# A change to a kernel

A Trainium2 kernel in Tile. Each change is traced through the code before it is run; then its result is given, and at the end why.

## The inputs

From the reference program:

~~~python
D_MODEL = 4096
BATCH = 1
SEQ = 128
DEPTH = 1
DEC_BATCH = 1
DEC_SEQ = 256
PAST_LEN = 128
GRID_W = 64
MIX_WIDTH = D_MODEL
RET_DK = 256
RET_DV = 256
RET_HEADS = D_MODEL // 512
RET_WIDTH = RET_HEADS * RET_DV
GDN_DK = 128
GDN_DV = 128
GDN_HEADS = D_MODEL // 256
GDN_WIDTH = GDN_HEADS * GDN_DV
CONV_K = 5
CHUNK = 64
ROPE_BASE = 10000.0
EPS = 1e-6
PROJ_SIZES = (RET_HEADS * RET_DK, RET_HEADS * RET_DK, RET_WIDTH, RET_WIDTH,
              GDN_HEADS * GDN_DK * 2 + GDN_WIDTH, GDN_WIDTH,
              GDN_HEADS, GDN_HEADS, GDN_HEADS, GDN_HEADS)
PROJ_DIM = sum(PROJ_SIZES)
kernel_name = "hybrid_retention_gdn_diffusion_step"
_first_inputs = setup_inputs
_narrow_inputs = setup_inputs
~~~

The reference program's inputs, by name, type and shape:

~~~text
x_prompt: float32 [1, 128, 4096]
x_sample: float32 [1, 256, 4096]
state_ret_fwd: float32 [1, 1, 8, 256, 256]
state_ret_bwd: float32 [1, 1, 8, 256, 256]
state_gdn_fwd: float32 [1, 1, 16, 128, 128]
state_gdn_bwd: float32 [1, 1, 16, 128, 128]
c: float32 [1, 4096]
c_ctx: float32 [4096]
w_ada: float32 [1, 4096, 12288]
b_ada: float32 [1, 12288]
norm_w: float32 [1, 4096]
w_in: float32 [1, 4096, 16448]
ret_decay_fwd: float32 [1, 8]
ret_decay_bwd: float32 [1, 8]
conv_w: float32 [1, 5, 6144]
gdn_a_log_fwd: float32 [1, 16]
gdn_a_log_bwd: float32 [1, 16]
gdn_dt_bias_fwd: float32 [1, 16]
gdn_dt_bias_bwd: float32 [1, 16]
gdn_norm_w: float32 [1, 128]
w_out: float32 [1, 4096, 4096]
final_norm_w: float32 [4096]
~~~

## The kernel

This version passes the check below. Parts that the changes do not touch are left out, as marked.

~~~python
from contextlib import ExitStack
import concourse.bass as bass
import concourse.tile as tile
from concourse import mybir
from concourse._compat import with_exitstack
F32 = mybir.dt.float32
F32R = mybir.dt.float32r
AF = mybir.ActivationFunctionType
ALU = mybir.AluOpType
AX = mybir.AxisListType
PSUM = bass.MemoryType.PSUM
DRAM = bass.MemoryType.DRAM
D = 4096
NK = 32
T = 384
EPS = 1e-6
NEG = -1e30
C_ID, C_TF, C_TB, C_NF, C_NB, C_ONE, C_SEL = 0, 128, 256, 384, 512, 640, 768
C_N = 770
R_ROPE, R_D, R_T = 0, 512, 896
R_N = 902
SEGS = ((0, 128), (128, 384))
SIZES = (2, 2, 2, 2, 4, 4, 4, 4, 4, 4)
LENT = (9, 13, 17, 21)
FIRST = (0, 1, 2, 3) + LENT
STAGES = (tuple((g, 0, 2) for g in FIRST),
          tuple((g, 2, 4) for g in FIRST),
          tuple((g, 4, 6) for g in FIRST),
          tuple((g, 6, 8) for g in FIRST) + ((25, 0, 8), (29, 0, 8)),
          tuple((g, 8, 12) for g in (0, 1) + LENT) + ((28, 0, 8),),
          ((0, 12, 16), (1, 12, 16), (20, 0, 16), (16, 0, 8)),
          ((0, 16, 20), (1, 16, 20), (8, 0, 20), (12, 0, 8)),
          ((0, 20, 24), (1, 20, 24), (24, 0, 24)),
          ((0, 24, 28), (1, 24, 28), (15, 0, 24)))
TAIL = 8
ADA_RING = 5
RAW_LIVE = 8
SLOT = 1000.0
PRE = 5
RING = 5
RAW_RING = 4
PACE = 1.4
CG = 166e3
CR = 45e3
COST = {"gates": 35e3, "gdn": CG, "ret": CR}
FMIN = 0.5
FLOOR = 600.0
GATE = 1500
FMAX = 1.0
MARGIN = 1200.0
MIN_SLOT = 500.0
AHEAD = 5
LAST = 10
XLEAD = 4
LEAD = 3
GATE_W = 384
GATE_END = 10
WAIT1 = 5000
WAIT2 = 8000
@with_exitstack
def hybrid_step(ctx: ExitStack, tc: tile.TileContext, x_prompt, x_sample, state_ret_fwd, state_ret_bwd,
                state_gdn_fwd, state_gdn_bwd, c, c_ctx, w_ada, b_ada, norm_w, w_in, ret_decay_fwd,
                ret_decay_bwd, conv_w, gdn_a_log_fwd, gdn_a_log_bwd, gdn_dt_bias_fwd, gdn_dt_bias_bwd,
                gdn_norm_w, w_out, final_norm_w, consts, rconsts, y_prompt, y_sample, new_ret_fwd,
                new_ret_bwd, new_gdn_fwd, new_gdn_bwd):
    nc = tc.nc
    V, A, G, PE, SP = nc.vector, nc.scalar, nc.gpsimd, nc.tensor, nc.sync
    ctx.enter_context(tc.manual_schedule())
    x_unit = [x_prompt[0], x_sample[0, 0:128], x_sample[0, 128:256]]
    y_unit = [y_prompt[0], y_sample[0, 0:128], y_sample[0, 128:256]]
    w_ada, w_in, w_out = w_ada[0], w_in[0], w_out[0]
    s_ret = (state_ret_fwd[0, 0], state_ret_bwd[0, 0])
    s_gdn = (state_gdn_fwd[0, 0], state_gdn_bwd[0, 0])
    n_ret = (new_ret_fwd[0, 0], new_ret_bwd[0, 0])
    n_gdn = (new_gdn_fwd[0, 0], new_gdn_bwd[0, 0])
    const = ctx.enter_context(tc.tile_pool(name="const", bufs=1))
    upool = ctx.enter_context(tc.tile_pool(name="upool", bufs=1))
    wpool = ctx.enter_context(tc.tile_pool(name="wpool", bufs=2))
    dpool = ctx.enter_context(tc.tile_pool(name="dpool", bufs=1, space=DRAM))
    ps_main = ctx.enter_context(tc.tile_pool(name="ps_main", bufs=1, space=PSUM))
    uh, ul = [None] * (NK // 2), [None] * (NK // 2)
    def pair(part, m, dtype=F32R):
        return upool.tile([128, 2, T], dtype, tag=f"{part}{m}", name=f"{part}{m}")
    def high(k):
        return uh[k // 2][:, k % 2]
    def low(k):
        return ul[k // 2][:, k % 2]
    ident = const.tile([128, 128], F32, name="ident")
    half_c = const.tile([128, 2, 12], F32, name="half_c")
    ones = const.tile([128, 32], F32, name="ones")
    cst = const.tile([128, 2 * NK + 32], F32, name="cst")
    mid_ctx = ExitStack()
    mid = mid_ctx.enter_context(tc.tile_pool(name="mid", bufs=1))
    rawp = mid_ctx.enter_context(tc.tile_pool(name="rawp", bufs=1))
    neg = mid.tile([128, 2, 128], F32, name="neg")
    cw = mid.tile([128, 240], F32, name="cw")
    gnw = mid.tile([128, 1], F32, name="gnw")
    rcon = mid.tile([128, R_N], F32, name="rcon")
    gt_beta = mid.tile([128, 2, 16, 3], F32, name="gt_beta")
    gt_ngc = mid.tile([128, 2, 16, 3], F32, name="gt_ngc")
    gt_eg = mid.tile([128, 2, 16, 3], F32, name="gt_eg")
    gt_neg = mid.tile([128, 2, 16, 3], F32, name="gt_neg")
    gt_egt = mid.tile([128, 2, 16, 3], F32, name="gt_egt")
    gt_ket = mid.tile([128, 2, 16, 3], F32, name="gt_ket")
    lgam = mid.tile([128, 2, 8], F32, name="lgam")
    rq_dec = mid.tile([128, 2, 2, 8], F32, name="rq_dec")
    rk_dec = mid.tile([128, 2, 8], F32, name="rk_dec")
    G.memset(ones, 1.0)
    G.memset(half_c[:, 0], -0.5)
    G.memset(half_c[:, 1], 0.5)
    def power(out, x, plus):
        n = 1
        for v in x.shape[1:]:
            n *= v
        e = half_c[:, plus, 0:n]
        if len(x.shape) == 3:
            e = e.rearrange("p (a b) -> p a b", a=x.shape[1])
        elif len(x.shape) == 4:
            e = e.rearrange("p (a b c) -> p a b c", a=x.shape[1], b=x.shape[2])
        G.tensor_tensor(out, x, e, op=ALU.pow)
    d_part = dpool.tile([32, 128, 4 * T], F32, name="d_part")
    d_gc = dpool.tile([96, 128], F32, name="d_gc")
    d_m = [dpool.tile([48, 1024], F32, name=f"d_m{i}") for i in range(2)]
    d_x = [dpool.tile([48, 1024], F32, name=f"d_x{i}") for i in range(2)]
    d_mix = [dpool.tile([128, T], F32, name=f"d_mix{i}") for i in range(NK)]
    d_gate = dpool.tile([2, D], F32, name="d_gate")
    bg_list = []
    urgent = []
    clock = {"next": 0.0, "now": 0.0}
    left, due = {}, {}
    def pace(tag, ns):
        base = -ns if ns and ns < 0 else (SLOT if ns is None else max(MIN_SLOT, PACE * ns))
        if tag[0] not in COST:
            return base
        left[tag] = left.get(tag, COST[tag[0]]) - base
        if ns and ns < 0:
            return base
        kind, p = tag
        rem, end = max(left[tag], base), tag
        if kind != "gdn" and p < 7:
            rem, end = rem + COST["gdn"], ("gdn", p + 1)
        return max(FLOOR, base * min(FMAX, max(FMIN, (due[end] - clock["now"] - MARGIN) / rem)))
    def bg_step():
        while urgent:
            try:
                return pace(("urgent", 0), next(urgent[0]))
            except StopIteration:
                urgent.pop(0)
        while bg_list:
            tag, job = bg_list[0]
            try:
                return pace(tag, next(job))
            except StopIteration:
                bg_list.pop(0)
        return SLOT
    def bg_drain(tag=None):
        while bg_list and (tag is None or any(t == tag for t, _ in bg_list)):
            bg_step()
    def slot(ns):
        clock["now"] += ns
        clock["next"] -= ns
        if clock["next"] <= 0:
            clock["next"] = max(clock["next"], -SLOT) + bg_step()
    oc = {}
    def load_piece(src, chunks, k0, nk, ring=None):
        shape = [128, nk, len(chunks), chunks[0][1]]
        if ring:
            raw = ring(shape)
        else:
            raw = wpool.tile(shape, F32, tag="raw", name="raw", bufs=RAW_RING)
        for i, (c0, cn) in enumerate(chunks):
            SP.dma_start(out=raw[:, :, i, :],
                         in_=src[k0 * 128:(k0 + nk) * 128, c0:c0 + cn].rearrange("(k p) n -> p k n", p=128))
        return raw
    later = []
    def split_tile(raw, shape, place=None):
        if place:
            h, lo = place
        else:
            h = wpool.tile(shape, F32R, tag="wh", name="wh", bufs=RING)
            lo = wpool.tile(shape, F32R, tag="wl", name="wl", bufs=RING)
        A.copy(h, raw)
        V.tensor_tensor(lo, raw, h.bitcast(F32), op=ALU.subtract)
        if later:
            later.pop(0)()
        return h, lo
    class Gemm:
        slots = 1920.0
        def __init__(self, kind, src, chunks, ks, done, pre=None, rows=None):
            self.kind, self.src, self.chunks, self.done, self.pre = kind, src, chunks, done, pre
            self.ks = ks
            self.rows = rows or (lambda k: k)
            self.ps = self.ps_alloc = self.raw = None
            self.batch, self.lend = 2, None
            self.hold = []
            self.pieces = [(self, i) for i in range(len(ks))]
        def prepare(self, i):
            if i % 2 == 0:
                self.raw = load_piece(self.src, self.chunks, self.rows(self.ks[i]), min(2, len(self.ks) - i))
            return split_tile(self.raw[:, i % 2], [128, 2, 256], self.lend and self.lend(i))
        def compute(self, i, hl):
            if self.ps is None:
                if self.ps_alloc:
                    self.ps = [self.ps_alloc(n) for n in range(3)]
                else:
                    if self.kind == "T":
                        while urgent:
                            bg_step()
                    shape, m = ([128, T], 4) if self.kind == "T" else ([128, 512], 3)
                    self.ps = [ps_main.tile(shape, F32, tag=f"mm{n}", name=f"mm{n}") for n in range(m)]
            if self.pre and i + PRE >= len(self.ks):
                self.pre()
                self.pre = None
            self.hold.append((i, hl))
            end = len(self.ks) - 1
            if i < end and (i == 0 or i > end - self.batch):
                return 1 if self.lend and self.lend(i) else 0
            for n, ps in enumerate(self.ps):
                for m, (h, lo) in self.hold:
                    k = self.ks[m]
                    st, sp = m == 0, m == end
                    if self.kind == "T":
                        wh = h[:, n // 2, (n % 2) * 128:(n % 2) * 128 + 128]
                        wl = lo[:, n // 2, (n % 2) * 128:(n % 2) * 128 + 128]
                        PE.matmul(ps, wh, high(k), start=st, stop=False)
                        PE.matmul(ps, wh, low(k), start=False, stop=False)
                        PE.matmul(ps, wl, high(k), start=False, stop=sp)
                        slot(3 * 160)
                    else:
                        a, b = high(k)[:, n * 128:n * 128 + 128], low(k)[:, n * 128:n * 128 + 128]
                        PE.matmul(ps, a, h, start=st, stop=False)
                        PE.matmul(ps, a, lo, start=False, stop=False)
                        PE.matmul(ps, b, h, start=False, stop=sp)
                        slot(3 * 213)
                if i == end:
                    self.done(n, ps)
            n = len([m for m, _ in self.hold if m == i or not (self.lend and self.lend(m))])
            self.hold = []
            return n
    class Gates:
        slots = 0.0
        def __init__(self, done):
            self.done = done
            self.ps = None
            self.pieces = [(self, i) for i in range(0, NK, 8)]
        def prepare(self, i):
            raw = load_piece(w_in, [(16384, 64)], i, 8)
            return split_tile(raw[:, :, 0], [128, 8, 64])
        def compute(self, i, hl):
            h, lo = hl
            if self.ps is None:
                self.ps = ps_main.tile([64, T], F32, tag="mm3", name="gps")
            for j in range(8):
                k = i + j
                PE.matmul(self.ps, h[:, j], high(k), start=(k == 0), stop=False)
                PE.matmul(self.ps, h[:, j], low(k), start=False, stop=False)
                PE.matmul(self.ps, lo[:, j], high(k), start=False, stop=(k == NK - 1))
            if i + 8 == NK:
                self.done(self.ps)
            return 1
    class Ada:
        slots = 450.0
        def __init__(self, c0, width, ps_alloc, done, ring):
            self.c0, self.width, self.ps_alloc, self.done, self.ring = c0, width, ps_alloc, done, ring
            self.ps = None
            self.pieces = [(self, i) for i in range(0, width // 256 * NK, 4)]
        def prepare(self, i):
            return load_piece(w_ada, [(self.c0 + 256 * (i // NK), 256)], i % NK, 4, self.ring)
        def compute(self, i, raw):
            if self.ps is None:
                self.ps = self.ps_alloc()
            cs = slice(256 * (i // NK), 256 * (i // NK) + 256)
            for q in range(4):
                k = i % NK + q
                PE.matmul(self.ps[32 * q:32 * q + 32, cs], cst[:, 2 * k:2 * k + 32], raw[:, q, 0],
                          start=(k < 4), stop=(k >= NK - 4), tile_position=(0, 32 * q))
            slot(450)
            if i + 4 == self.width // 256 * NK:
                self.done(self.ps)
            return 1
    class GateSum:
        slots = 0.0
        def __init__(self, c0, width):
            self.c0, self.width = c0, width
            self.pieces = [(self, i) for i in range(0, NK, 2)]
        def prepare(self, i):
            raw = load_piece(w_ada, [(2 * D + self.c0, self.width)], i, 2)
            if i == 0:
                tag = (lambda v: f"ga{v}") if oc else (lambda v: "gsb")
                self.acc = [(oc["sb"] if oc else mx).tile([128, T], F32, tag=tag(v), name="gacc", bufs=2)
                            for v in range(2)]
            def add(q):
                for v, acc in enumerate(self.acc):
                    a, w = acc[:, 0:self.width], cst[:, 2 * (i + q) + v:2 * (i + q) + v + 1]
                    if i + q == 0:
                        V.tensor_scalar(a, raw[:, q, 0], scalar1=w, scalar2=None, op0=ALU.mult)
                    else:
                        V.scalar_tensor_tensor(out=a, in0=raw[:, q, 0], scalar=w, in1=a, op0=ALU.mult, op1=ALU.add)
            while later:
                later.pop(0)()
            add(0)
            if i + 2 < NK:
                later.append(lambda: add(1))
            else:
                add(1)
        def compute(self, i, hl):
            if i + 2 == NK:
                urgent.append(self.fin())
            return 1
        def fin(self):
            n, sb = self.width // 2, self.acc[0]
            parts = [(32 * q, q // 2, n * (q % 2)) for q in range(4)]
            yield GATE
            ps = ps_main.tile([128, T // 2], F32, tag="mm3", name="gsum")
            for r, v, o in parts:
                PE.matmul(ps[r:r + 32, 0:n], ones, self.acc[v][:, o:o + n], start=True, stop=True, tile_position=(0, r))
            yield
            for r, v, o in parts:
                c0 = 2 * D + self.c0 + o
                G.dma_start(out=sb[r:r + 32, 0:n], in_=b_ada[0, c0:c0 + n].partition_broadcast(32))
            yield 2000
            V.tensor_tensor(sb[:, 0:n], ps[:, 0:n], sb[:, 0:n], op=ALU.add)
            for r, v, o in parts:
                G.dma_start(out=d_gate[v:v + 1, self.c0 + o:self.c0 + o + n], in_=sb[r:r + 1, 0:n])
            clock["gate"] = self.c0 + self.width
    class Do:
        slots = 0.0
        def __init__(self, fn, wall=False):
            self.fn, self.wall = fn, wall
            self.pieces = [(self, 0)]
        def prepare(self, i):
            return None
        def compute(self, i, hl):
            self.fn()
            return 1
    dues = {}
    def run_pieces(pieces):
        t = 0.0
        for obj, i in pieces:
            if (id(obj), i) in dues:
                due[dues[id(obj), i]] = t
            t += obj.slots
        ready, nxt = {}, 0
        out = {"do": 0, "ada": 0, "w": 0}
        room = {"do": len(pieces), "ada": ADA_RING - 1, "w": RING - 1}
        kind = lambda o: "do" if isinstance(o, (Do, GateSum)) else ("ada" if isinstance(o, Ada) else "w")
        for idx, (obj, i) in enumerate(pieces):
            while nxt < len(pieces) and (nxt <= idx or not getattr(pieces[nxt - 1][0], "wall", False) and out[kind(pieces[nxt][0])] < room[kind(pieces[nxt][0])]):
                o, j = pieces[nxt]
                ready[nxt] = o.prepare(j)
                out[kind(o)] += 1
                nxt += 1
            out[kind(obj)] -= obj.compute(i, ready.pop(idx))
    st_ctx = ExitStack()
    st = st_ctx.enter_context(tc.tile_pool(name="st", bufs=1))
    ps_st = st_ctx.enter_context(tc.tile_pool(name="ps_st", bufs=2, space=PSUM))
    con = st.tile([128, C_N], F32, tag="spill", name="con", bufs=2)
    boot = st.tile([64, 4, 128], F32, tag="spill", name="boot", bufs=2)
    crow = boot[:, 0]
    SP.dma_start(out=con, in_=consts)
    SP.dma_start(out=crow[0:32], in_=c_ctx.rearrange("(k p) -> k p", p=128))
    SP.dma_start(out=crow[32:64], in_=c[0].rearrange("(k p) -> k p", p=128))
    V.tensor_copy(ident, con[:, C_ID:C_ID + 128])
    V.tensor_copy(neg.rearrange("p d s -> p (d s)"), con[:, C_NF:C_NF + 256])
    def psb():
        return ps_st.tile([128, 512], F32, tag="s", name="s")
    ps = psb()
    PE.transpose(ps[:, 0:64], crow, ident[0:64, 0:64])
    G.memset(cst[:, 2 * NK:], 0.0)
    A.activation(cst[:, 0:2 * NK].rearrange("p (k b) -> p b k", b=2), ps[:, 0:64].rearrange("p (b k) -> p b k", b=2), AF.Silu)
    brow, nrow, grow = boot[:, 1], boot[0:32, 2], boot[0:1, 3]
    vrow = st.tile([120, 2, 128], F32, tag="u32", name="vrow", bufs=2)
    G.dma_start(out=brow, in_=b_ada[0, 0:2 * D].rearrange("(k p) -> k p", p=128))
    G.dma_start(out=nrow, in_=norm_w[0].rearrange("(k p) -> k p", p=128))
    G.dma_start(out=grow, in_=gdn_norm_w[0:1, :])
    for i in range(2):
        n0 = 120 * i
        G.dma_start(out=vrow[:, i], in_=conv_w[0].rearrange("t (n p) -> (t n) p", p=128)[n0:n0 + 120])
    bT = st.tile([128, 64], F32, name="bT")
    nT = st.tile([128, 32], F32, name="nT")
    ps = psb()
    PE.transpose(ps[:, 0:64], brow, ident[0:64, 0:64])
    PE.transpose(ps[:, 64:96], nrow, ident[0:32, 0:32])
    PE.transpose(ps[:, 96:97], grow, ident[0:1, 0:1])
    for i in range(2):
        PE.transpose(ps[:, 128 + 120 * i:248 + 120 * i], vrow[:, i], ident[0:120, 0:120])
    V.tensor_copy(bT, ps[:, 0:64])
    V.tensor_copy(nT, ps[:, 64:96])
    V.tensor_copy(gnw, ps[:, 96:97])
    V.tensor_copy(cw, ps[:, 128:368])
    ring = lambda shape: st.tile(shape, F32, tag="adar", name="adar", bufs=ADA_RING)
    sx = st.tile([128, 3, NK // 2], F32, name="sx")
    ss = st.tile([128, 3], F32, name="ssx")
    rx = st.tile([128, 3], F32, name="rx")
    xs = [pair("uh", m, F32).rearrange("p k (n c) -> p k n c", n=3) for m in range(NK // 2)]
    def xload(m):
        for n in range(3):
            xv = xs[m][:, :, n]
            SP.dma_start(out=xv, in_=x_unit[n][:, 256 * m:256 * m + 256].rearrange("p (k c) -> p k c", c=128))
            junk = st.tile([128, 2, 128], F32, tag="u32" if n < 2 else "asb", name="junk", bufs=2)
            if n < 2:
                A.activation(junk, xv, AF.Square, accum_out=sx[:, n, m:m + 1])
            else:
                V.tensor_tensor(junk, xv, xv, op=ALU.mult)
                V.tensor_reduce(sx[:, n, m:m + 1], junk, axis=AX.XY, op=ALU.add)
    def xnorm():
        V.tensor_reduce(ss, sx, axis=AX.X, op=ALU.add)
        V.tensor_scalar(ss, ss, scalar1=1.0 / D, scalar2=EPS, op0=ALU.mult, op1=ALU.add)
        power(rx, ss, 0)
        xscale(0)
        G.dma_start(out=rcon, in_=rconsts)
    shT = st.tile([128, NK, 2], F32, name="shT")
    mT = st.tile([128, NK, 2], F32, name="mT")
    bounds = [sum(SIZES[:i]) for i in range(len(SIZES) + 1)]
    def ada_done(s, which):
        k0, nk = bounds[s], SIZES[s]
        def done(ps):
            sb = st.tile([128, 512], F32, tag="asb", name="asb", bufs=2)
            A.copy(sb[:, 0:128 * nk], ps[:, 0:128 * nk])
            bg_list.append((("u", s), fin(sb)))
            if which:
                bg_list.append((("u", s), uprep(s)))
        def fin(sb):
            yield 1000
            p2 = psb()
            for q in range(nk):
                PE.transpose(p2[:, 128 * q:128 * q + 128], sb[:, 128 * q:128 * q + 128], ident)
            yield
            p2v = p2[:, 0:128 * nk].rearrange("p (q g b) -> p q b g", g=4, b=32)[:, :, 0:2]
            bb = bT[:, 32 * which + k0:32 * which + k0 + nk].unsqueeze(2).to_broadcast([128, nk, 2])
            out = (mT if which else shT)[:, k0:k0 + nk]
            V.tensor_reduce(out, p2v, axis=AX.X, op=ALU.add)
            V.tensor_tensor(out, out, bb, op=ALU.add)
            if which:
                V.scalar_tensor_tensor(out=out, in0=out, scalar=1.0,
                                       in1=nT[:, k0:k0 + nk].unsqueeze(2).to_broadcast([128, nk, 2]),
                                       op0=ALU.add, op1=ALU.mult)
        return done
    def xscale(s):
        for m in range(bounds[s] // 2, bounds[s + 1] // 2):
            for n in range(3):
                V.tensor_scalar(xs[m][:, :, n], xs[m][:, :, n], scalar1=rx[:, n:n + 1], scalar2=None, op0=ALU.mult)
    def uprep(s):
        for m in range(bounds[s] // 2, bounds[s + 1] // 2):
            pk = []
            for j in range(2):
                ps = psb()
                for n in range(3):
                    PE.transpose(ps[:, 128 * n:128 * n + 128], xs[m][:, j, n], ident)
                pk.append(ps)
                yield
            uh[m], ul[m] = pair("uh", m), pair("ul", m)
            for j, ps in enumerate(pk):
                k = 2 * m + j
                u32 = st.tile([128, T], F32, tag="u32", name="u32", bufs=2)
                for b, (s0, s1) in enumerate(SEGS):
                    V.tensor_scalar(u32[:, s0:s1], ps[:, s0:s1], scalar1=mT[:, k, b:b + 1],
                                    scalar2=shT[:, k, b:b + 1], op0=ALU.mult, op1=ALU.add)
                A.copy(high(k), u32)
                V.tensor_tensor(low(k), u32, high(k).bitcast(F32), op=ALU.subtract)
                yield
        if s + 1 < len(SIZES):
            xscale(s + 1)
    groups = []
    for p in range(8):
        groups.append(("T", [(10240 + 256 * p, 256), (8192 + 256 * p, 256)]))
        groups.append(("T", [(12288 + 256 * p, 256), (14336 + 256 * p, 256)]))
        groups.append(("N", [(256 * p, 256), (2048 + 256 * p, 256)]))
        groups.append(("N", [(4096 + 256 * p, 256), (6144 + 256 * p, 256)]))
    rts = [{} for _ in range(16)]
    owner = lambda g: (("gdn", "ret")[g // 2 % 2], g // 4)
    kept = {}
    live = []
    def new_raw(owner):
        while len(live) >= RAW_LIVE:
            bg_drain(live[0])
            assert live[0] != owner
            o = live[0]
            while live and live[0] == o:
                live.pop(0)
        live.append(owner)
        return rawp.tile([128, 768], F32, tag="raw", name="rawt", bufs=RAW_LIVE)
    def part_done(g, first, k1):
        if g >= 4 and g not in LENT:
            return (spill_done(g, groups[g][0]),)
        pre, done = sum_done(g, None if first else "sbuf", False)
        if g in LENT:
            def pre():
                if first:
                    kept[g] = [pair("ul", NK // 2 - 2 * LENT.index(g) - 1 - i, F32).rearrange("p k t -> p (k t)")
                               for i in range(2)]
            if k1 == max(b for st in STAGES for h, _, b in st if h == g):
                add = done
                def done(n, ps):
                    add(n, ps)
                    if n == (3 if groups[g][0] == "T" else 2):
                        for i in range(2):
                            G.dma_start(out=d_part[g][:, 768 * i:768 * i + 768], in_=kept[g][i])
        return done, pre
    def sum_done(g, partial, last):
        kind, own, rt = groups[g][0], owner(g), rts[g // 2]
        def pre():
            if partial != "sbuf":
                kept[g] = [new_raw(own) for _ in range(2)]
            if partial == "dram":
                for i in range(2):
                    G.dma_start(out=kept[g][i], in_=d_part[g][:, 768 * i:768 * i + 768])
        def done(n, ps):
            box = kept[g]
            if kind == "T":
                t = box[n // 2][:, T * (n % 2):T * (n % 2) + T]
                if partial:
                    V.tensor_tensor(t, ps, t, op=ALU.add)
                else:
                    A.copy(t, ps)
            else:
                for i in range(2):
                    t = box[i][:, 256 * n:256 * n + 256]
                    if partial:
                        V.tensor_tensor(t, ps[:, 256 * i:256 * i + 256], t, op=ALU.add)
                    else:
                        (A.copy if i else V.tensor_copy)(t, ps[:, 256 * i:256 * i + 256])
            if last and n == (3 if kind == "T" else 2):
                for i, nm in enumerate("vz" if g % 2 else ("qk" if own[0] == "ret" else "kq")):
                    rt[nm] = box[i]
                if g % 2 == 0:
                    bg_list.append((own, gdn(own[1], rt) if own[0] == "gdn" else ret(own[1], rt)))
        return pre, done
    def spill_done(g, kind):
        box = {}
        def done(n, ps):
            if n == 0:
                box["t"] = st.tile([128, 4 * T], F32, tag="spill", name="spill", bufs=2)
            t = box["t"]
            if kind == "T":
                (A.copy if n % 2 else V.tensor_copy)(t[:, T * n:T * n + T], ps)
            else:
                for i in range(2):
                    o = 768 * i + 256 * n
                    (A.copy if i else V.tensor_copy)(t[:, o:o + 256], ps[:, 256 * i:256 * i + 256])
            if n == (3 if kind == "T" else 2):
                G.dma_start(out=d_part[g], in_=t)
        return done
    def interleave(a, b):
        out = []
        ia = ib = 0
        while ia < len(a) or ib < len(b):
            if ib >= len(b) or (ia < len(a) and ia * len(b) <= ib * len(a)):
                out.append(a[ia])
                ia += 1
            else:
                out.append(b[ib])
                ib += 1
        return out
    def ada_units(ada):
        return [ada[i:i + 2] for i in range(0, len(ada), 2)]
    def flat(units):
        return [p for u in units for p in (u if isinstance(u, list) else [u])]
    def ada_pieces(s):
        ps = [Ada(128 * bounds[s] + D * w, 128 * SIZES[s], lambda: ps_st.tile([128, 512], F32, tag="ada", name="ada"),
                  ada_done(s, w), ring) for w in range(2)]
        return ps[0].pieces + ps[1].pieces
    xl = []
    for m in range(NK // 2):
        xl += Do(lambda m=m: xload(m)).pieces
    xl += Do(xnorm).pieces
    pieces = xl[:XLEAD] + interleave(ada_pieces(0), xl[XLEAD:])
    ahead = ada_pieces(1)
    reached = {}
    for s, segs in enumerate(STAGES):
        gp = []
        for g, k0, k1 in segs:
            gp += Gemm(groups[g][0], w_in, groups[g][1], list(range(k0, k1)), *part_done(g, k0 == 0, k1)).pieces
            reached[g] = k1
        tail = min(TAIL, len(gp) // 2)
        pieces += Do(lambda s=s: bg_drain(("u", s)), s == 0).pieces + flat(interleave(ada_units(ahead), gp[:-tail]))
        ahead = ada_pieces(s + 2) if s + 2 < len(SIZES) else []
        n = len(ahead) * tail // len(gp)
        n -= n % 2
        pieces += flat(interleave(gp[-tail:], ada_units(ahead[:n])))
        ahead = ahead[n:]
    def bank():
        return ps_bg.tile([128, 512], F32, tag="bg", name="bg")
    def conv(dst, x, ct):
        w = lambda t: cw[:, 48 * t + ct:48 * t + ct + 1]
        A.activation(dst, x, AF.Copy, scale=w(2))
        for t in (0, 1, 3, 4):
            o = t - 2
            for a, b in SEGS:
                lo, hi = max(a, a - o), min(b, b - o)
                V.scalar_tensor_tensor(out=dst[:, lo:hi], in0=x[:, lo + o:hi + o], scalar=w(t),
                                       in1=dst[:, lo:hi], op0=ALU.mult, op1=ALU.add)
            yield 650
    def softplus(x, y, s, ac):
        V.tensor_scalar(y, x, scalar1=-1.0, scalar2=None, op0=ALU.mult)
        V.tensor_tensor(y, y, x, op=ALU.min)
        A.activation(y, y, AF.Exp)
        yield 500
        V.tensor_scalar(s, y, scalar1=2.0, scalar2=None, op0=ALU.add)
        V.reciprocal(s, s)
        yield 1200
        V.tensor_tensor(s, s, y, op=ALU.mult)
        V.tensor_tensor(y, s, s, op=ALU.mult)
        V.tensor_scalar(ac, y, scalar1=2.0 / 17.0, scalar2=2.0 / 15.0, op0=ALU.mult, op1=ALU.add)
        yield 900
        for m in (13, 11, 9, 7, 5, 3, 1):
            V.tensor_tensor(ac, ac, y, op=ALU.mult)
            V.tensor_scalar(ac, ac, scalar1=2.0 / m, scalar2=None, op0=ALU.add)
            yield 600
        V.tensor_tensor(ac, ac, s, op=ALU.mult)
        V.tensor_scalar(x, x, scalar1=0.0, scalar2=None, op0=ALU.max)
        V.tensor_tensor(x, x, ac, op=ALU.add)
        yield 900
    def gates(graw):
        sh = [128, 2, 16, 3]
        gall = mx.tile([128, 4, 96], F32, tag="S", name="gall", bufs=2)
        ga, t1, t2, t3 = (gall[:, i].rearrange("p (d h n) -> p d h n", d=2, h=16) for i in range(4))
        con = mx.tile([128, 3, 128], F32, tag="acc", name="con2", bufs=2)
        par = mx.tile([128, 5, 16], F32, tag="d15", name="par", bufs=2)
        G.dma_start(out=con[:, 0:2], in_=consts[:, C_TF:C_TF + 256].rearrange("p (a b) -> p a b", a=2))
        G.dma_start(out=con[:, 2], in_=consts[:, C_ONE:C_ONE + 128])
        for d, (a, b, r) in enumerate(((gdn_dt_bias_fwd, gdn_a_log_fwd, ret_decay_fwd),
                                       (gdn_dt_bias_bwd, gdn_a_log_bwd, ret_decay_bwd))):
# ... lines 624 to 661 left out
        gT = mx.tile([96, 128], F32, tag="d15", name="gT", bufs=2)
# ... lines 663 to 679 left out
    def u3(ap):
        return ap.rearrange("p (n t) -> p n t", n=3)
    def gdn(p, rt):
        own = ("gdn", p)
        kT = rt["k"].rearrange("p (i t) -> p i t", i=2)
        qT = rt["q"].rearrange("p (i t) -> p i t", i=2)
        heads = (2 * p, 2 * p + 1)
        gr = []
        S = []
        for i, h in enumerate(heads):
            t = mx.tile([128, 2, T], F32, tag="gr", name="gr", bufs=2)
            G.dma_start(out=t, in_=d_gc.rearrange("(d h n) t -> h d (n t)", d=2, h=16)[h].partition_broadcast(128))
            gr.append(t)
            t = mx.tile([128, 2, 2, 128], F32, tag="S", name="S", bufs=2)
# ... lines 694 to 696 left out
        for x, base in ((kT, 16), (qT, 0)):
            acc = [mx.tile([128, T], F32, tag="acc", name="acc", bufs=2) for _ in range(2)]
# ... lines 699 to 704 left out
        ss = mx.tile([128, 2, 2, 3], F32, tag="ss", name="ss")
        rs = mx.tile([128, 2, 2, 3], F32, tag="rs", name="rs")
        nk = mx.tile([128, 2, 3], F32, tag="nk", name="nk")
        r2 = mx.tile([128, 2, 3], F32, tag="r2", name="r2")
        nb = mx.tile([128, 2, 2, 3], F32, tag="nb", name="nb")
        br = mx.tile([128, 2, 2, 3], F32, tag="br", name="br")
        kts = mx.tile([128, 2, 2, 3], F32, tag="kts", name="kts")
        cq = mx.tile([128, 2, 3], F32, tag="cq", name="cq")
# ... lines 713 to 740 left out
        for i in range(2):
            t = mx.tile([128, 4, 128], F32, tag="kt", name="kt", bufs=2)
# ... lines 743 to 750 left out
        U = mx.tile([128, 2, 6, 128], F32, tag="U", name="U")
# ... lines 752 to 772 left out
        dd = mx.tile([128, 12, 32], F32, tag="d15", name="dd", bufs=2)
# ... lines 774 to 783 left out
        M = mx.tile([128, 32, 32], F32, tag="M", name="M")
        G.dma_start(out=M[0:48].rearrange("p i j -> p (i j)"), in_=dm)
        yield
        tmp = mx.tile([128, 1024], F32, tag="tmp", name="tmp")
# ... lines 788 to 822 left out
        P1 = mx.tile([128, 6, 32], F32, tag="d15", name="P1", bufs=2)
# ... lines 824 to 855 left out
        P2 = mx.tile([128, 6, 64], F32, tag="d15", name="P2", bufs=2)
# ... lines 857 to 868 left out
        yield
        while "v" not in rt:
            yield
        vT = rt["v"].rearrange("p (i t) -> p i t", i=2)
        zT = rt["z"].rearrange("p (i t) -> p i t", i=2)
        acc = [mx.tile([128, T], F32, tag="acc", name="acc", bufs=2) for _ in range(2)]
# ... lines 875 to 892 left out
        wk = [mx.tile([128, 8, 128], F32, tag=tg, name="wk") for tg in ("M", "tmp")]
# ... lines 894 to 910 left out
        def vnew(units):
            pp = []
            for i in range(2):
                ps = bank()
                for j, (d, n, src) in enumerate(units):
                    PE.matmul(ps[:, 128 * j:128 * j + 128], U[:, d, 3 * i + n], vn[i][:, 0] if src is None else xx[i][:, src],
                              start=True, stop=True)
                pp.append(ps)
# ... lines 919 to 956 left out
        for i, h in enumerate(heads):
            o = mx.tile([128, 3, 128], F32, tag="d15", name="o", bufs=2)
# ... lines 959 to 968 left out
        c2 = mx.tile([128, 2, 3], F32, tag="c2", name="c2")
# ... lines 970 to 987 left out
    def ret(h, rt):
        q, k = (rt[x].rearrange("p (n c) -> p n c", n=3) for x in "qk")
        S = mx.tile([128, 2, 2, 256], F32, tag="M", name="Sr")
        for d in range(2):
            G.dma_start(out=S[:, :, d], in_=s_ret[d][h].rearrange("(a p) v -> p a v", p=128))
        W = mx.tile([128, 1536], F32, tag="U", name="Wr")
        PT, Dm = W[:, 0:640], W[:, 640:1024]
        dif, Db = rcon[:, R_D:R_D + 384], W[:, 1024:1408]
        V.tensor_scalar(Dm, dif, scalar1=0.0, scalar2=lgam[:, 0, h:h + 1], op0=ALU.max, op1=ALU.mult)
        V.tensor_scalar(Db, dif, scalar1=0.0, scalar2=lgam[:, 1, h:h + 1], op0=ALU.min, op1=ALU.mult)
        yield 600
# ... lines 999 to 1003 left out
        for x in (q, k):
# ... lines 1005 to 1007 left out
            t = mx.tile([128, 4, 2, 2, 64], F32, tag="tmp", name="rt")
# ... lines 1009 to 1019 left out
        for nm, x in (("q", q), ("k", k)):
            t = mx.tile([128, 2, T], F32, tag="gr", name="qkT", bufs=2)
# ... lines 1022 to 1028 left out
        kd = mx.tile([128, 2, 256], F32, tag="kt", name="kd", bufs=2)
# ... lines 1030 to 1046 left out
        for n in (1, 2):
# ... lines 1048 to 1051 left out
            yield
        while "v" not in rt:
            yield
        v, gz = (rt[x].rearrange("p (n c) -> p n c", n=3) for x in "vz")
# ... lines 1056 to 1063 left out
        o = [mx.tile([128, 2, 256], F32, tag="S", name="o_r", bufs=2) for _ in range(2)]
# ... lines 1065 to 1072 left out
        ss = mx.tile([128, 3], F32, tag="ss", name="ssr")
# ... lines 1074 to 1078 left out
        so = mx.tile([128, 2, 2, 256], F32, tag="tmp", name="so_r")
# ... lines 1080 to 1099 left out
    def gates_done(ps):
        graw = mx.tile([64, T], F32, tag="acc", name="graw", bufs=2)
        V.tensor_copy(graw, ps)
        bg_list.append((("gates", -1), gates(graw)))
    mx = ps_bg = x64 = None
    mx_ctx = ExitStack()
    def open_mixers():
        nonlocal mx, ps_bg, x64
        bg_drain()
        st_ctx.close()
        mx = mx_ctx.enter_context(tc.tile_pool(name="mx", bufs=1))
        ps_bg = mx_ctx.enter_context(tc.tile_pool(name="ps_bg", bufs=4, space=PSUM))
        x64 = [mx.tile([128, 6, 64], F32, name=f"x64_{d}") for d in range(2)]
        G.memset(x64[0][0:32, :, 32:64], 0.0)
        G.memset(x64[1][96:128, :, 0:32], 0.0)
    pieces += Do(open_mixers).pieces + Gates(gates_done).pieces
    gate_sums = [GateSum(c0, min(GATE_W, D - c0)).pieces for c0 in range(0, D, GATE_W)]
    for p in range(8):
        gp = []
        for g in range(4 * p, 4 * p + 4):
# ... lines 1120 to 1122 left out
            gm = Gemm(kind, w_in, chunks, list(range(k0, NK)), done, pre)
            if g % 4 == 0 and g:
                dues[id(gm), max(0, len(gm.pieces) - PRE)] = ("gdn", g // 4 - 1)
            gp += gm.pieces
        if p:
# ... lines 1128 to 1131 left out
    def mix_load(j):
        bg_drain(("ret" if j // 2 % 2 else "gdn", j // 4))
        while urgent:
            bg_step()
        mixl[j] = mx.tile([128, T], F32, tag="gsb", name="mixl", bufs=2)
        G.dma_start(out=mixl[j], in_=d_mix[rowk[j]])
    def mix_put(j):
        A.copy(high(j), mixl[j])
        V.tensor_tensor(low(j), mixl[j], high(j).bitcast(F32), op=ALU.subtract)
    def open_out():
        bg_drain()
        mx_ctx.close()
        mid_ctx.close()
        oc["sb"] = ctx.enter_context(tc.tile_pool(name="op", bufs=1))
        oc["ps"] = ctx.enter_context(tc.tile_pool(name="ps_out", bufs=1, space=PSUM))
        oc["hw"] = oc["sb"].tile([128, 3, D], F32, name="hw")
        oc["sq"] = oc["sb"].tile([128, 3, 8], F32, name="sq")
        oc["rstd"] = oc["sb"].tile([128, 3], F32, name="rstd")
    def final(n):
        hw, r = oc["hw"], oc["rstd"][:, n:n + 1]
        V.tensor_reduce(r, oc["sq"][:, n], axis=AX.X, op=ALU.add)
        V.tensor_scalar(r, r, scalar1=1.0 / D, scalar2=EPS, op0=ALU.mult, op1=ALU.add)
        power(r, r, 0)
# ... lines 1155 to 1164 left out
    def out_done(c0):
        box = {}
        cs = slice(c0, c0 + 512)
        def pre():
            if not oc:
                open_out()
            bg_drain(("out", c0 - 512))
            op = oc["sb"]
            assert clock["gate"] >= c0 + 512
            box["x"] = op.tile([128, 3, 512], F32, tag="xo", name="xo", bufs=1)
            box["g"] = op.tile([128, 2, 512], F32, tag="go", name="go")
            box["w"] = op.tile([128, 512], F32, tag="wo", name="wo")
# ... lines 1177 to 1180 left out
        def done(n, ps):
            bg_list.append((("out", c0), rest(n, ps)))
        def rest(n, ps):
            yield
            t = oc["sb"].tile([128, 512], F32, tag="to", name="to", bufs=3)
            V.tensor_tensor(t, ps, box["g"][:, min(n, 1)], op=ALU.mult)
            yield
            V.tensor_tensor(t, t, box["x"][:, n], op=ALU.add)
            yield
            V.tensor_tensor(oc["hw"][:, n, cs], t, box["w"], op=ALU.mult)
            A.activation(t, t, AF.Square, accum_out=oc["sq"][:, n, c0 // 512:c0 // 512 + 1])
            yield
            if c0 + 512 == D:
                yield from final(n)
        return pre, done
    def place(i):
        m = i - NK + LAST
        return m >= 0 and [t[m].rearrange("p k t -> p (k t)")[:, 0:512].rearrange("p (a b) -> p a b", a=2)
                           for t in (uh, ul)]
    behind = []
    for i in range(8):
# ... lines 1202 to 1204 left out
        if i % 2:
            gm.ps_alloc = lambda n: oc["ps"].tile([128, 512], F32, tag=f"o{n}", name=f"o{n}")
        if i == 7:
            gm.batch, gm.lend = LAST, place
        if i == 0:
            dues[id(gm), 27 - AHEAD] = ("gdn", 7)
            dues[id(gm), 29 - AHEAD] = ("ret", 7)
            seq = pieces[-AHEAD:] + gm.pieces
            del pieces[-AHEAD:]
# ... lines 1214 to 1224 left out
_INS = ["x_prompt", "x_sample", "state_ret_fwd", "state_ret_bwd", "state_gdn_fwd", "state_gdn_bwd", "c", "c_ctx",
        "w_ada", "b_ada", "norm_w", "w_in", "ret_decay_fwd", "ret_decay_bwd", "conv_w", "gdn_a_log_fwd",
        "gdn_a_log_bwd", "gdn_dt_bias_fwd", "gdn_dt_bias_bwd", "gdn_norm_w", "w_out", "final_norm_w"]
_OUTS = [(1, 128, 4096), (1, 256, 4096), (1, 1, 8, 256, 256), (1, 1, 8, 256, 256), (1, 1, 16, 128, 128),
# ... lines 1229 to 1247 left out
def kernel(**inputs):
# ... lines 1249 to 1257 left out
    for name, a in named:
        arrays[f"in_{name}_dram"] = a
        args.append(nc.dram_tensor(f"in_{name}_dram", a.shape, _mybir.dt.from_np(a.dtype), kind="ExternalInput").ap())
    for i, shape in enumerate(_OUTS):
        args.append(nc.dram_tensor(f"out_{i}_dram", shape, F32, kind="ExternalOutput").ap())
# ... lines 1263 to 1267 left out
~~~

## The check

Each version is built for the chip and then run in the instruction-level simulator with its race detector on. The run must end, and the outputs must be finite and agree with the reference within bounds. A version can fail by a data race, a semaphore race, a deadlock, NaN or inf, wrong values, a read of memory that it has not written, or a refusal by the build. The simulator fills memory that was never written with NaN and refuses most reads of bytes that still belong to an earlier tile. Tile gives a tile its slot at its first write; tiles of one tag take their slots in the order in which the code first writes them, while other ready work may be reordered; a deadlock over slots is found when the kernel is built.

## Change 1, to the kernel above

~~~diff
--- before.py
+++ after.py
@@ -39,14 +39,17 @@
 PRE = 5
 RING = 5
 RAW_RING = 4
-PACE = 1.4
-CG = 166e3
-CR = 45e3
-COST = {"gates": 35e3, "gdn": CG, "ret": CR}
+PACE = 1.0
+CG = 130e3
+CR = 28e3
+SPLIT = 690.0
+STEP = 300.0
+BACKLOG = 1500.0
+COST = {"gates": 26e3, "gdn": CG, "ret": CR}
 FMIN = 0.5
 FLOOR = 600.0
 GATE = 1500
-FMAX = 1.0
+FMAX = 2.0
 MARGIN = 1200.0
 MIN_SLOT = 500.0
 AHEAD = 5
@@ -126,7 +129,9 @@
     d_gate = dpool.tile([2, D], F32, name="d_gate")
     bg_list = []
     urgent = []
-    clock = {"next": 0.0, "now": 0.0}
+    clock = {"next": 0.0, "now": 0.0, "dve": 0.0}
+    def dve(ns):
+        clock["dve"] = max(clock["dve"], clock["now"]) + ns
     left, due = {}, {}
     def pace(tag, ns):
         base = -ns if ns and ns < 0 else (SLOT if ns is None else max(MIN_SLOT, PACE * ns))
@@ -143,13 +148,17 @@
     def bg_step():
         while urgent:
             try:
-                return pace(("urgent", 0), next(urgent[0]))
+                ns = next(urgent[0])
+                dve(STEP)
+                return pace(("urgent", 0), ns)
             except StopIteration:
                 urgent.pop(0)
         while bg_list:
             tag, job = bg_list[0]
             try:
-                return pace(tag, next(job))
+                ns = next(job)
+                dve(STEP if ns is None or ns < 0 else ns)
+                return pace(tag, ns)
             except StopIteration:
                 bg_list.pop(0)
         return SLOT
@@ -159,7 +168,7 @@
     def slot(ns):
         clock["now"] += ns
         clock["next"] -= ns
-        if clock["next"] <= 0:
+        if clock["next"] <= 0 and clock["dve"] - clock["now"] < BACKLOG:
             clock["next"] = max(clock["next"], -SLOT) + bg_step()
     oc = {}
     def load_piece(src, chunks, k0, nk, ring=None):
@@ -181,6 +190,7 @@
             lo = wpool.tile(shape, F32R, tag="wl", name="wl", bufs=RING)
         A.copy(h, raw)
         V.tensor_tensor(lo, raw, h.bitcast(F32), op=ALU.subtract)
+        dve(SPLIT)
         if later:
             later.pop(0)()
         return h, lo
@@ -291,6 +301,7 @@
                             for v in range(2)]
             def add(q):
                 for v, acc in enumerate(self.acc):
+                    dve(1.5 * self.width)
                     a, w = acc[:, 0:self.width], cst[:, 2 * (i + q) + v:2 * (i + q) + v + 1]
                     if i + q == 0:
                         V.tensor_scalar(a, raw[:, q, 0], scalar1=w, scalar2=None, op0=ALU.mult)
@@ -511,6 +522,7 @@
                 t = box[n // 2][:, T * (n % 2):T * (n % 2) + T]
                 if partial:
                     V.tensor_tensor(t, ps, t, op=ALU.add)
+                    dve(SPLIT)
                 else:
                     A.copy(t, ps)
             else:
~~~

### Trace

1. The hunks in order.
 - Constants: PACE 1.4 to 1.0, CG 166e3 to 130e3, CR 45e3 to 28e3, gates 35e3 to 26e3, FMAX 1.0 to 2.0. New: SPLIT, STEP, BACKLOG.
 - `clock` gains `"dve"`, with the helper `dve(ns)`.
 - `bg_step` keeps `ns`, calls `dve`, then `pace`.
 - `slot` adds a second condition, `clock["dve"] - clock["now"] < BACKLOG`.
 - `split_tile`, `GateSum.add` and the T branch of `sum_done` call `dve`.
 No tile, tag, bank, shape, operand or engine instruction is added or removed. Only the places where background steps are emitted move.

2. Names and types. `dve` is defined before `bg_step`, `split_tile`, `Gemm` and `sum_done` are called. SPLIT, STEP and BACKLOG are module constants. A bare `yield` gives `ns` None, and `dve(STEP if ns is None or ns < 0 else ns)` tests None first. In the urgent branch `ns` is used only by `pace`, which tests `ns and ns < 0`. `next()` still raises StopIteration inside its own try. No build-time Python error arises in the printed lines.

3. Can the gate stop background work for ever? `slot` adds to `clock["now"]` before the test, and `dve` grows only by finite amounts. Every forced path (`bg_drain`, `while urgent: bg_step()`) bypasses the gate. Jobs can therefore be late, but they are not lost: `open_mixers` and `open_out` call `bg_drain()` with no tag.

4. Can a late `uprep` leave `high(k)` unwritten? Each stage begins with `Do(lambda s=s: bg_drain(("u", s)), s == 0)`, and the list is FIFO, so fin and uprep of s are emitted before the first Gemm compute of stage s. `open_mixers` drains s = 9 before `Gates`, which reads all 32 k. Closed.

5. Tag `asb`, two slots. `ada_done` writes `asb` at once, while its reader `fin` is a background job. Would a third `asb` come before the first reader?
 - Stage 0: gp has 16 pieces, tail 8, n = 16*8//16 = 8. So w0 of ada(2) ends in stage 0, after w0 and w1 of ada(1). That is three `asb` tiles in one stage.
 - Time in stage 0: 8 gemms of about 3840 plus 24 Ada pieces of 450 gives about 41500.
 - DVE at the start: drain of u0 at 1000 + 5 * 300 = 2500, plus four splits 2760, about 5300. The gate opens once this is below now + 1500. A gemm adds 1380 against 3840, so it opens within about two gemms.
 - w0 of ada(1) ends near 7400 and the third `asb` near 37700, leaving many steps between. Closed for stage 0.

6. Stage 1, where T partial sums now add to the account. A T gemm costs 4*690 + 2*690 = 4140 of DVE. The four lent gemms each come with one Ada unit (900), so 4740 of time passes. The slack is 600 a gemm, about two background steps once at the limit. The fins outstanding there belong to ada(2) w1, which comes in the N and early part, and ada(3) w0 at the end. The next stage drains u2. In stage 2, fin(3, w0) has the whole stage before ada(4) w0 (n = 32*8//16 = 16). The N gemms 2 and 3 add no partial cost (the dve call is in the T branch only), so the gate opens there. Stage 3 and stage 4 have n = 32*8//32 = 8, which ends no w0 early. Closed.

7. The lent `ul` slots. `kept[g]` takes ul15 down to ul8, k = 16 and up, from stage 0 until the DMA at k1 = 12 in stage 4. `uprep(6)` writes ul8 and ul9; it is queued only when ada(6) w1 ends, in stage 5. Faster pacing cannot pull it ahead of its queueing. Closed.

8. `new_raw`. With 8 live tiles the third owner calls `bg_drain(live[0])`. Could that spin on `while "v" not in rt`? Owners come as gdn p (g = 4p, 4p+1), ret p, then gdn p+1. When g = 4p+4 asks for its tiles, group 4p+1 has finished and set `rt["v"]`. An owner holds four tiles, so `live[0] != owner` holds. A slower job means a longer forced drain, not a cycle. It uses `ps_bg`, whose tag "bg" is separate from mm0 to mm3.

9. PSUM tag mm3. `GateSum.fin` takes "mm3", as a T gemm does. A T gemm runs `while urgent: bg_step()` before it allocates, and that loop is not gated. A fin delayed by the backlog is thus finished there. An N gemm does not take mm3. Where the GateSum pieces are placed is left out, but the diff does not move them.

10. Tag `gsb`, two slots: the pair `acc` of one GateSum, and `mixl`. The next GateSum writes its `acc` on VectorE in `prepare(0)`. If the previous fin is not yet emitted then, its `V.tensor_tensor(sb...)` lies behind a write that waits for it, a slot cycle. Can the gate cause this? A GateSum piece charges 2*2*1.5*384 = 2304, a split 690, against 1917 of time for a gemm piece. One GateSum piece per gemm piece gains about 1077 a piece; one per two pieces gains 1842 against 1917, so an existing backlog barely falls. After a dense sum of 16 pieces the backlog may be 17 us, and the fin would wait about 13 plain pieces unless a T gemm comes first.

11. What bounds step 10: a T gemm drains urgent, `mix_load` drains urgent before its tile, and a forced `bg_drain` with a pending job runs urgent first. Two sums with no such point between would be exposed. The placement is in the omitted lines, so the cycle is possible but not shown.

12. `assert clock["gate"] >= c0 + 512`. `mix_load` flushes urgent, and in the output phase a split costs 690 against 1917 of time, so the gate mostly stays open. Urgent has priority over the "out" jobs. The last sum covers 3840 to 4096, needed only at c0 = 3584. The placement is again unseen; nothing printed makes it late.

13. Data passing through DRAM. `mix_load` reads `d_mix` after `bg_drain` of the owner, so the read is emitted after the write, and dependency tracking orders them. Values do not depend on the clock.

14. Weighing. Nothing arithmetic changes, and every consumer is behind a drain that the new gate does not touch. The riskiest point is the delayed `GateSum.fin` against the next `gsb` pair; `while urgent: bg_step()` in the T gemm is the line that closes it wherever a T gemm lies between. The remaining doubt is a slot deadlock. The forecast is a pass.

Verdict before the run: it passes the check (chance of passing: 70 in 100).

### Result

The version deadlocked.

~~~text
DeadlockException: Deadlock detected!
Tile wh_18073 (needed by I-18075, InstTensorCopy from kernel.py::191) is waiting for a slot of tag 'wh' (without tag= or offset=, a tile's tag is its name) of pool 'wpool' (bufs=5); all of that tag's slots are held by wh_17962, wh_17975, wh_18006, wh_18010, wh_18067.
Tile gacc_18017 (needed by I-18019, InstTensorScalarPtr from kernel.py::307) is waiting for a slot of tag 'gsb' of pool 'mx' (bufs=2); all of that tag's slots are held by gacc_15535, gacc_18016.
Tile mm3_18039 (needed by I-18058, InstMatmult from kernel.py::235) is waiting for a slot of tag 'mm3' (without tag= or offset=, a tile's tag is its name) of pool 'ps_main' (bufs=1); all of that tag's slots are held by gsum_18020.
Tile raw_18131 (needed by I-18132, InstDMACopy from kernel.py::181) is waiting for a slot of tag 'raw' (without tag= or offset=, a tile's tag is its name) of pool 'wpool' (bufs=4); all of that tag's slots are held by raw_18014, raw_18064, raw_18089, raw_18124.
If the tiles on a line above must be live at the same time, raise bufs= for their tag or give some of them another tag.
  line 1275, in kernel: with _tile.TileContext(nc) as tc:
~~~

## Trying a fix

Step 10's cycle: gacc_18017 waits behind gacc_15535, while gsum_18020, numbered after I-18019, puts the old sum's VectorE add behind that write; mm3_18039 then waits for gsum_18020. A repair can flush `urgent` before the next pair. The output phase's `pre` lacks that flush too.

~~~diff
--- before.py
+++ after.py
@@ -297,4 +297,6 @@
             raw = load_piece(w_ada, [(2 * D + self.c0, self.width)], i, 2)
             if i == 0:
+                while urgent:
+                    bg_step()
                 tag = (lambda v: f"ga{v}") if oc else (lambda v: "gsb")
                 self.acc = [(oc["sb"] if oc else mx).tile([128, T], F32, tag=tag(v), name="gacc", bufs=2)
@@ -1179,4 +1181,6 @@
         cs = slice(c0, c0 + 512)
         def pre():
+            while urgent:
+                bg_step()
             if not oc:
                 open_out()
~~~

The old sum's add and DMAs are now emitted before the next pair's first writes, so VectorE no longer waits for work behind itself. The flush in `pre` also settles `clock["gate"]` and the old pair before `mx` closes. The new risk is a flush inside an open T gemm, whose mm3 would still be held, or a sum whose last compute follows the next prepare. Both rest on left-out placement, which passed before the change, so a pass is likely. Chance of passing: 80 in 100.

The patched version passed the check.

The run confirms that emitting a pending `fin` before the next pair cures the fault for the check; the patched version was not run on a chip. The flush in `pre` was not tested alone and is not proven necessary: the tags `ga0` and `ga1` have two slots each. Both flushes give up some of the change's backlog pacing, and a flush that finds `urgent` not empty ends with a step from `bg_list` if one is left. That no T gemm is open at `prepare(0)` was a guess at left-out placement.

## Why change 1 failed

By the check's text and the message, a slot goes to a tile at its first write, and tiles of one tag are first written in code order. Under `tc.manual_schedule()`, which fixes each engine's order here, a write that waits for a slot therefore cannot stand on VectorE ahead of an instruction on which the freeing of that slot depends. The version before the change was built, so there `fin` was emitted early enough. The new backlog test is the likely cause of the delay; `FMAX` at 2.0 can also stretch the wait, and no run separates them.

On a chip. The build stops while the instructions are being ordered, so no program exists and nothing reaches a chip.

The trace in hindsight. Step 10 found the right cycle and a plausible delay. Its own exception, "unless a T gemm comes first", is where it goes wrong. Step 11 left the cycle possible but took only sums with no draining point between them to be exposed, and step 14 named `while urgent: bg_step()` in the T gemm as the line that closes it. Step 14 is also false where it puts every consumer behind a drain: the first write of the new pair is behind none. Step 3 leans on `bg_drain()` with no tag, which does not run `urgent` when `bg_list` is empty. That loop is in `compute`, while the new pair is written in `prepare`, which `run_pieces` calls ahead: `ready[nxt] = o.prepare(j)`, with `"do": len(pieces)` and `"w": RING - 1`. The next sum's `prepare(0)` can be emitted before a T gemm placed between the sums drains anything in its own `compute`. The ids in the message fit this order.

Reading `run_pieces` beside step 10 would have shown that a drain in `compute` does not guard a write in `prepare`. Step 9 has the same gap, since it checked `mm3` alone. The arithmetic of step 10 recounts correctly: 2304 + 690 - 1917 = 1077, and 15500 / 1227 gives about 13 pieces. The patched drain in `prepare` helps only where the last `compute` of the old sum has already put its `fin` in `urgent`; that rests on the left-out placement and on the run that passed.

To carry over. When a change may delay a background step that frees a slot, compare it with the next first write of that tag in emission order, including writes made by a prefetching `prepare`. A drain in a later `compute` does not protect such a write.
